# Start-up of the first layer: loading x by feature columns, splitting the first weight slab into halves, taking the operand's high and low parts straight from PSUM, and interleaving the transposes with the first product

A Trainium2 kernel in raw Bass, reviewed for correctness before it was run.

## The reference

~~~python
import math
import jax, jax.numpy as jnp
from jax import lax
import numpy as np
D_MODEL = 1024
BATCH = 1
SEQ = 512
DEPTH = 2
N_A = DEPTH // 2
N_B = DEPTH - N_A
CONV_WIDTH = 3
N_HEADS = 8
HEAD_DIM = 64
V_DIM = 2 * HEAD_DIM
D_FF = 4 * D_MODEL
Q_BLOCK = 128
EPS = 1e-6
NEG_INF = -1e30
kernel_name = "yoco_shortconv_diffattn_trunk"
def rms_norm(x, g):
    xf = x.astype(jnp.float32)
    y = xf * lax.rsqrt(jnp.mean(xf * xf, axis=-1, keepdims=True) + EPS)
    return (y * g.astype(jnp.float32)).astype(x.dtype)
def lambda_init_fn(layer_idx):
    return 0.8 - 0.6 * math.exp(-0.3 * layer_idx)
def short_conv_mixer(h, w_in, conv_w, w_out):
    bcv = h @ w_in
    b_gate, c_gate, v = jnp.split(bcv, 3, axis=-1)
    u = c_gate * v
    u = lax.conv_general_dilated(
        u, conv_w[:, None, :].astype(u.dtype),
        window_strides=(1,), padding=[(CONV_WIDTH - 1, 0)],
        dimension_numbers=("NWC", "WIO", "NWC"),
        feature_group_count=D_MODEL)
    return (b_gate * u) @ w_out
def squared_relu_mlp(h, w_up, w_down):
    a = jax.nn.relu(h @ w_up)
    return (a * a) @ w_down
def shared_kv(x, kv_norm, w_kv, k_norm):
    b, s, _ = x.shape
    kv = rms_norm(x, kv_norm) @ w_kv
    k = kv[..., :N_HEADS * 2 * HEAD_DIM].reshape(b, s, N_HEADS, 2, HEAD_DIM)
    k = rms_norm(k, k_norm)
    v = kv[..., N_HEADS * 2 * HEAD_DIM:].reshape(b, s, N_HEADS, V_DIM)
    return k, v
def diff_attention(h, k, v, w_q, q_norm, lq1, lk1, lq2, lk2, sub_norm, w_o, lam_init):
    b, s, _ = h.shape
    q = (h @ w_q).reshape(b, s, N_HEADS, 2, HEAD_DIM)
    q = rms_norm(q, q_norm)
    lam = (jnp.exp(jnp.sum(lq1.astype(jnp.float32) * lk1.astype(jnp.float32)))
           - jnp.exp(jnp.sum(lq2.astype(jnp.float32) * lk2.astype(jnp.float32)))
           + lam_init)
    scale = HEAD_DIM ** -0.5
    outs = []
    for i in range(s // Q_BLOCK):
        q_end = (i + 1) * Q_BLOCK
        qb = q[:, i * Q_BLOCK:q_end]
        kb = k[:, :q_end]
        vb = v[:, :q_end]
        sc = jnp.einsum('bqhcd,bkhcd->bhcqk', qb, kb,
                        preferred_element_type=jnp.float32) * scale
        q_pos = i * Q_BLOCK + jnp.arange(Q_BLOCK)
        k_pos = jnp.arange(q_end)
        causal = k_pos[None, :] <= q_pos[:, None]
        p = jax.nn.softmax(jnp.where(causal, sc, NEG_INF), axis=-1)
        a = p[:, :, 0] - lam * p[:, :, 1]
        outs.append(jnp.einsum('bhqk,bkhe->bqhe', a.astype(vb.dtype), vb))
    o = jnp.concatenate(outs, axis=1)
    o = rms_norm(o, sub_norm) * (1.0 - lam_init)
    return o.reshape(b, s, N_HEADS * V_DIM) @ w_o
def setup_inputs(seed: int = 0) -> dict:
    key = jax.random.key(seed)
    ks = jax.random.split(key, 24)
    f32 = jnp.float32
    def nrm(k, shape, scale):
        return jax.random.normal(k, shape, f32) * scale
    def gain(k, shape):
        return 1.0 + 0.02 * jax.random.normal(k, shape, f32)
    D = D_MODEL
    return {
        "x": jax.random.normal(ks[0], (BATCH, SEQ, D), f32),
        "a_norm": gain(ks[1], (N_A, D)),
        "a_w_in": nrm(ks[2], (N_A, D, 3 * D), D ** -0.5),
        "a_conv": nrm(ks[3], (N_A, CONV_WIDTH, D), CONV_WIDTH ** -0.5),
        "a_w_out": nrm(ks[4], (N_A, D, D), D ** -0.5),
        "kv_norm": gain(ks[5], (D,)),
        "w_kv": nrm(ks[6], (D, N_HEADS * 2 * HEAD_DIM + N_HEADS * V_DIM), D ** -0.5),
        "k_norm": gain(ks[7], (HEAD_DIM,)),
        "b_norm": gain(ks[8], (N_B, D)),
        "w_q": nrm(ks[9], (N_B, D, N_HEADS * 2 * HEAD_DIM), D ** -0.5),
        "q_norm": gain(ks[10], (N_B, HEAD_DIM)),
        "lam_q1": nrm(ks[11], (N_B, HEAD_DIM), 0.1),
        "lam_k1": nrm(ks[12], (N_B, HEAD_DIM), 0.1),
        "lam_q2": nrm(ks[13], (N_B, HEAD_DIM), 0.1),
        "lam_k2": nrm(ks[14], (N_B, HEAD_DIM), 0.1),
        "sub_norm": gain(ks[15], (N_B, V_DIM)),
        "w_o": nrm(ks[16], (N_B, N_HEADS * V_DIM, D), (N_HEADS * V_DIM) ** -0.5),
        "mlp_norm": gain(ks[17], (DEPTH, D)),
        "w_up": nrm(ks[18], (DEPTH, D, D_FF), D ** -0.5),
        "w_down": nrm(ks[19], (DEPTH, D_FF, D), D_FF ** -0.5),
    }
def reference(x, a_norm, a_w_in, a_conv, a_w_out, kv_norm, w_kv, k_norm,
              b_norm, w_q, q_norm, lam_q1, lam_k1, lam_q2, lam_k2, sub_norm,
              w_o, mlp_norm, w_up, w_down):
    k_sh = None
    v_sh = None
    for l in range(DEPTH):
        if l < N_A:
            x = x + short_conv_mixer(rms_norm(x, a_norm[l]), a_w_in[l],
                                     a_conv[l], a_w_out[l])
        else:
            j = l - N_A
            x = x + diff_attention(rms_norm(x, b_norm[j]), k_sh, v_sh, w_q[j],
                                   q_norm[j], lam_q1[j], lam_k1[j], lam_q2[j],
                                   lam_k2[j], sub_norm[j], w_o[j],
                                   lambda_init_fn(l))
        x = x + squared_relu_mlp(rms_norm(x, mlp_norm[l]), w_up[l], w_down[l])
        if l == N_A - 1:
            k_sh, v_sh = shared_kv(x, kv_norm, w_kv, k_norm)
    return x
_drawn_inputs = setup_inputs
def setup_inputs(seed=0):
    import zlib
    import numpy as np
    out = dict(_drawn_inputs(seed))
    spreads = {}
    factors = {'kv_norm': 6.849,
     'k_norm': 8.0,
     'b_norm': 8.0,
     'q_norm': 8.0,
     'lam_k1': 3.357,
     'lam_q2': 3.85,
     'lam_k2': 5.641,
     'sub_norm': 8.0,
     'mlp_norm': 2.83}
    for name, (base, spread) in spreads.items():
        noise = np.random.default_rng([zlib.crc32(name.encode()), seed]).standard_normal(out[name].shape)
        drawn = base * np.exp(spread * noise) if base else spread * noise
        out[name] = __import__('jax').numpy.asarray(drawn.astype(out[name].dtype))
    for name, factor in factors.items():
        out[name] = (out[name] * factor).astype(out[name].dtype)
    return out
~~~

## The kernel before

This version passed the check below.

Parts that the change does not touch are left out, as marked.

~~~python
import math
from contextlib import ExitStack
import concourse.bass as bass
from concourse import mybir
F32 = mybir.dt.float32
F32R = mybir.dt.float32r
BF16 = mybir.dt.bfloat16
ALU = mybir.AluOpType
ACT = mybir.ActivationFunctionType
AX_X = mybir.AxisListType.X
P = 128
T = 512
TB = T // P
D = 1024
KC = D // P
NQ = 4
H = 8
HD = 64
EPS = 1e-6
NEG = -1e30
LAM_INIT = 0.8 - 0.6 * math.exp(-0.3 * 1)
SLAB = 1024
N_PAR = 12
RAW = 2
RING = 4
AHEAD = 2
ACC = 4
BC, STAT = 6, 7
B_Q, B_AT, B_O, B_BC = 4, 5, 6, 7
HEAD_AHEAD = 2
Q_BANK = (B_AT, B_Q)
KV_BANKS = 6
K_T_AFTER = 7
WO_BANK = (B_Q, 1, 2, 3, 0, 1, 2, 3)
WO_SPLITS = ((4, 5), (), (6,), (7,), (), (), (8,), (), (9,))
N_IN, N_OUT = 24, 8
S_IN = 0
S_OUT = S_IN + N_IN
S_MLP0 = S_OUT + N_OUT
S_KV = S_MLP0 + NQ * 16
S_Q = S_KV + 16
S_WO = S_Q + H
S_MLP1 = S_WO + 8
S_END = S_MLP1 + NQ * 16
U_IN, U_OUT, U_MLP0, U_KV, U_WO, U_MLP1 = 0, 24, 32, 96, 112, 120
I_A, I_Z, I_M0, I_KV, I_Q, I_O, I_M1 = range(7)
NORM_A, NORM_M0, NORM_B, NORM_M1 = range(4)
def slot(n):
    return (n % 2) if S_Q <= n < S_WO else n % RING
def freed(n):
    if S_Q + 2 <= n < S_WO + 2:
        return n - 1
    return n - RING + 1 if n >= RING else 0
def at_start(i):
    return isinstance(i, int) and i == 0
def heads(engine, head):
    head(0, 0, None, 1, 2)
    head(1, 1, 0, 2, 3)
# ... lines 59 to 63 left out
def build(nc, x, a_norm, a_w_in, a_conv, a_w_out, kv_norm, w_kv, k_norm, b_norm, w_q, q_norm,
          lam_q1, lam_k1, lam_q2, lam_k2, sub_norm, w_o, mlp_norm, w_up, w_down, out):
    with ExitStack() as ctx:
        def sb(name, shape, dt=F32):
            return ctx.enter_context(nc.sbuf_tensor(name, shape, dt))
        def sem(name):
            return ctx.enter_context(nc.semaphore(name))
# ... lines 71 to 102 left out
        oms = sb("oms", [P, 8])
        ors = sb("ors", [P, 8])
        nmax = sb("nmax", [P, 2, 2])
        bias = sb("bias", [P, 2, 2])
        rsum = sb("rsum", [P, 2, 2])
        rinv = sb("rinv", [P, 2, 2])
        ps = ctx.enter_context(nc.psum_tensor("ps", [P, 8, T], F32))
        g_a, g_m0, g_m1, g_kv, g_b = range(5)
        mix = [work[:, i * T:(i + 1) * T] for i in range(7)]
        U0 = 2 * T
        sqb = [work[:, 6 * T - 1024 + i * T:6 * T - 1024 + (i + 1) * T] for i in range(2)]
        p_buf = [work[:, (4 + 2 * i) * T:(6 + 2 * i) * T].rearrange("p (c k) -> p c k", c=2) for i in range(2)]
        at_hi = [ah[:, 0, :].rearrange("p (j q) -> p j q", j=2), ah[:, 2:4, :].rearrange("p a (j q) -> p (a j) q", j=2)]
        at_lo = [ah[:, 1, :].rearrange("p (j q) -> p j q", j=2), ah[:, 4:6, :].rearrange("p a (j q) -> p (a j) q", j=2)]
        q_hi, q_lo = [ah[:, 6 + 2 * b, :] for b in range(2)], [ah[:, 7 + 2 * b, :] for b in range(2)]
        k_hi, k_lo = [ah[:, 10 + 2 * b, :] for b in range(2)], [ah[:, 11 + 2 * b, :] for b in range(2)]
        v_hi, v_lo = ah[:, 14, :].rearrange("p (t e) -> p t e", t=TB), ah[:, 15, :].rearrange("p (t e) -> p t e", t=TB)
        v_all = kv[:, 8:16, :].rearrange("p a b -> p (a b)").rearrange("p (t f) -> p t f", t=TB)
        x_tok = kv[:, 0:8, :].rearrange("p a b -> p (a b)").rearrange("p (t f) -> p t f", t=TB)
        k_tok = [[kv[:, 4 * g:4 * g + 4, t * P:(t + 1) * P] for t in range(TB)] for g in range(2)]
        k_sq = [work[:, i * T:(i + 1) * T] for i in range(2)]
        sq_q = [work[:, T:2 * T], work[:, 3 * T:4 * T]]
        o_sb, o_sq = work[:, 2 * T:3 * T], work[:, 3 * T:4 * T]
        h_of = [h1, h2, h1, h2, h1, h2, h1]
        s_x = [sem(f"s_x{t}") for t in range(TB)]
        s_gain_a = sem("s_gain_a")
        s_conv = sem("s_conv")
        s_par = sem("s_par")
        s_raw = [sem(f"s_raw{i}") for i in range(RAW)]
        s_whi = sem("s_whi")
        s_wlo = sem("s_wlo")
        s_used = sem("s_used")
        s_acc = sem("s_acc")
        s_zero = sem("s_zero")
        s_cst = sem("s_cst")
        s_xt = sem("s_xt")
        s_xd = sem("s_xd")
        s_xa = sem("s_xa")
        s_hi = sem("s_hi")
        s_lo = sem("s_lo")
        s_sq = sem("s_sq")
        s_add = sem("s_add")
        s_nst = sem("s_nst")
        s_nms = sem("s_nms")
        s_nrc = sem("s_nrc")
        s_nbc = sem("s_nbc")
        s_rB = sem("s_rB")
        s_mix = sem("s_mix")
        s_r = sem("s_r")
        s_ahi = sem("s_ahi")
        s_alo = sem("s_alo")
        s_lam = sem("s_lam")
        s_ksq = sem("s_ksq")
        s_ksum = sem("s_ksum")
        s_kms = sem("s_kms")
        s_krs = sem("s_krs")
        s_kn = sem("s_kn")
        s_kT = sem("s_kT")
        s_kg = sem("s_kg")
        s_qsq = sem("s_qsq")
        s_qst = sem("s_qst")
# ... lines 164 to 186 left out
        s_fT = sem("s_fT")
        s_fc = sem("s_fc")
        s_out = sem("s_out")
        win_d = a_w_in.rearrange("l (k p) c -> p (l k) c", p=P)
        wout_d = a_w_out.rearrange("l (k p) c -> p (l k) c", p=P)
        wkv_d = w_kv.rearrange("(k p) c -> p k c", p=P)
        wq_d = w_q.rearrange("l (k p) c -> p (l k) c", p=P)
        wo_d = w_o.rearrange("l (k p) c -> p (l k) c", p=P)
        up_d = [w_up[l].rearrange("(k p) c -> p k c", p=P) for l in range(2)]
        dn_d = [w_down[l].rearrange("(k p) c -> p k c", p=P) for l in range(2)]
        out_d = out.rearrange("b (t p) d -> p (b t) d", p=P)
        x_d = x.rearrange("b (t p) d -> p (b t) d", p=P)
        block = ctx.enter_context(nc.Block())
        @block.sync
        def _(sp):
            def load(n, src, off=0):
                if n >= RAW:
                    sp.wait_ge(s_wlo, off + n - RAW + 1)
                dst = w_raw[:, n % RAW, :].rearrange("p (k c) -> p k c", k=src.shape[1])
                sp.dma_start(dst, src).then_inc(s_raw[n % RAW], 16)
            def small(dst, src):
                sp.dma_start(dst, src).then_inc(s_par, 16)
            def cols(w, c):
                return w[:, :, c * P:(c + 1) * P]
            def load_x(t):
                sp.dma_start(x_tok[:, t, :], x_d[:, t, :]).then_inc(s_x[t], 16)
            for t in range(TB - 1):
                load_x(t)
            for j in range(KC):
                for i, part in enumerate((1, 2, 0)):
                    load(S_IN + 3 * j + i, cols(win_d, part * KC + j))
                    if j == 0 and i == 0:
                        load_x(TB - 1)
                    if j == 0 and i == 1:
                        with nc.allow_non_contiguous_dma(reason="conv taps: one float a feature"):
                            sp.dma_start(conv[:, :, :], a_conv.rearrange("l w (k p) -> p (l w) k", p=P)).then_inc(s_conv, 16)
                if j == 2:
                    with nc.allow_non_contiguous_dma(reason="gains: one float a feature"):
                        small(gains[:, g_m0:g_m1 + 1, :], mlp_norm.rearrange("l (k p) -> p l k", p=P))
                        small(gains[:, g_kv, :], kv_norm.rearrange("(k p) -> p k", p=P))
                        small(gains[:, g_b, :], b_norm.rearrange("l (k p) -> p (l k)", p=P))
                if j == 4:
                    with nc.allow_non_contiguous_dma(reason="gains: one float a feature"):
                        for c in range(2):
                            small(hg[c * HD:(c + 1) * HD, 0:1], q_norm.rearrange("l d -> d l"))
                            small(hg[c * HD:(c + 1) * HD, 1:2], k_norm.rearrange("(d o) -> d o", o=1))
                        small(hg[:, 2:3], sub_norm.rearrange("l d -> d l"))
                if j == 6:
                    for i, v in enumerate((lam_q1, lam_k1, lam_q2, lam_k2)):
                        small(lamv[:, i, :], v.to_broadcast([P, HD]))
            for m in range(KC):
                load(S_OUT + m, cols(wout_d, m))
            def mlp(layer, base):
                with sp.Fori(0, NQ) as q:
                    for j in range(8):
                        load(base + j, up_d[layer][:, :, bass.ds(q * D + j * P, P)], q * 16)
                    for m in range(8):
                        load(base + 8 + m, dn_d[layer][:, bass.ds(q * KC, KC), m * P:(m + 1) * P], q * 16)
# ... lines 245 to 253 left out
            for m in range(KC):
                sp.wait_ge(s_fc, m + 1)
                sp.dma_start(out_d[:, :, m * P:(m + 1) * P],
                             kv[:, m, :].rearrange("p (t c) -> p t c", t=TB)).then_inc(s_out, 16)
            sp.wait_ge(s_out, 16 * KC)
        @block.gpsimd
        def _(pool):
            nc.gpsimd.memset(ident[:], 0.0).then_inc(s_zero, 1)
            nc.gpsimd.memset(maskb[:], 0.0).then_inc(s_zero, 1)
            pool.wait_ge(s_zero, 2)
# ... lines 264 to 283 left out
            def make_q_scale(h, b):
# ... lines 285 to 287 left out
                nc.gpsimd.tensor_tensor(q_scale[:, b, :].rearrange("p (t c) -> p t c", c=2),
                                        qpw[:].rearrange("p (t c) -> p t c", c=2),
                                        rcol[:, NORM_B, :].unsqueeze(2).to_broadcast([P, TB, 2]), ALU.mult).then_inc(s_qrs, 1)
            def out_scale(h):
                pool.wait_ge(s_oms, h + 1)
                nc.gpsimd.tensor_tensor(ors[:], oms[:], mhalf[:, 0:8], ALU.pow).then_inc(s_ors, 1)
            pool.wait_ge(s_alo, 32)
            pool.wait_ge(s_used, S_KV)
            for t, b, j in zero:
                nc.gpsimd.memset(t[b][:, j, 0:P].bitcast(F32), 0.0).then_inc(s_zero, 1)
            def k_lo_part(h, b):
                pool.wait_ge(s_khi, h + 1)
                nc.gpsimd.tensor_tensor(k_lo[b], kv[:, bass.ds(h, 1), :].rearrange("p a b -> p (a b)"), k_hi[b].bitcast(F32),
                                        ALU.subtract).then_inc(s_klo, 1)
            for g in range(2):
                pool.wait_ge(s_kms, g + 1)
# ... lines 304 to 307 left out
            def v_split(h):
                pool.wait_ge(s_vhi, h + 1)
                nc.gpsimd.tensor_tensor(v_lo, v_all[:, :, bass.ds(h * P, P)], v_hi.bitcast(F32), ALU.subtract).then_inc(s_vlo, 1)
            def out_lo(h):
                pool.wait_ge(s_hi, h + (8 * I_O + 1))
                nc.gpsimd.tensor_tensor(h2[:, 1, bass.ds(h, 1), :].rearrange("p a b -> p (a b)"), o_sb,
                                        h2[:, 0, bass.ds(h, 1), :].rearrange("p a b -> p (a b)").bitcast(F32),
                                        ALU.subtract).then_inc(s_lo, 1)
            def head(h, b, prev, nxt, far):
                if nxt is not None:
# ... lines 318 to 329 left out
        def _(pe):
            def wait_slab(n, off=0):
                pe.wait_ge(s_wlo, off + n + 1)
            def wait_acc(u, off=0):
                if u >= ACC:
                    pe.wait_ge(s_acc, off + u - ACC + 1)
            def product(bank, n, src, ks, wait_chunk=None):
                s = slot(n)
                for k in ks:
# ... lines 339 to 341 left out
                        last = nc.tensor.matmul(ps[:, bank, :], w[:, s, k * P:(k + 1) * P], src(half, k),
                                                start=(k == 0 and i == 0), stop=(k == KC - 1 and i == 2))
                return last
            def operand(i):
                return lambda half, k: h_of[i][:, half, k, :]
            def chunks_of(i):
                return lambda k: pe.wait_ge(s_lo, 8 * i + k + 1)
            def dense(n, u, i, first=False):
                wait_acc(u)
                wait_slab(n)
                product(u % ACC, n, operand(i), range(KC), chunks_of(i) if first else None).then_inc(s_used, 1)
            def norm_sums(i):
                pe.wait_ge(s_add, 8 * (i + 1))
                for t in range(TB):
                    last = nc.tensor.matmul(ps[:, STAT, 2 * t:2 * t + 2], sqsum[:, t * P:(t + 1) * P], ones2[:],
                                            start=True, stop=True)
                last.then_inc(s_nst, 1)
            def spread(bank, col, done):
                for t in range(TB):
                    last = nc.tensor.matmul(ps[:, bank, t * P:(t + 1) * P], col(t), ident[:], start=True, stop=True)
                last.then_inc(done, 1)
            def norm_spread(i):
                pe.wait_ge(s_nrc, i + 1)
                spread(BC, lambda t: rcol[:, i, t:t + 1].to_broadcast([P, P]), s_nbc)
            pe.wait_ge(s_zero, 5)
            pe.wait_ge(s_cst, 5)
            for t in range(TB):
                pe.wait_ge(s_x[t], 16)
                for hf in range(2):
                    for k in range(4):
                        c = (4 * hf + k) * P
                        last = nc.tensor.transpose(ps[:, 2 * t + hf, k * P:(k + 1) * P], x_tok[:, t, c:c + P], ident[:])
                    last.then_inc(s_xt, 1)
            pe.wait_ge(s_xd, TB - 1)
            pe.wait_ge(s_xa, TB + 1)
            for n in range(N_IN):
                dense(S_IN + n, U_IN + n, I_A, n == 0)
                if n == 1:
                    norm_sums(NORM_A)
                if n == 2:
                    norm_spread(NORM_A)
            for m in range(KC):
                dense(S_OUT + m, U_OUT + m, I_Z, m == 0)
            def mlp(layer, base, ubase, inp, norm):
                def quarter(q, first=False, last=False):
                    for j in range(8):
                        wait_acc(ubase + j, q * 16)
                        wait_slab(base + j, q * 16)
                        product((ubase + j) % ACC, base + j, operand(inp), range(KC),
                                chunks_of(inp) if first and j == 0 else None).then_inc(s_used, 1)
                        if first and j == 0:
                            norm_sums(norm)
                        if first and j == 1:
                            norm_spread(norm)
                    for m in range(8):
                        wait_acc(ubase + 8 + m, q * 16)
                        wait_slab(base + 8 + m, q * 16)
                        def act_chunk(k):
                            pe.wait_ge(s_alo, q * 8 + (32 * layer + k + 1))
                        product((ubase + m) % ACC, base + 8 + m, lambda half, k: ah[:, 8 * half + k, :],
                                range(KC), act_chunk if m == 0 else None).then_inc(s_used, 1)
                        if last and layer == 1 and m >= 1:
                            final(m - 1)
# ... lines 405 to 426 left out
            for n in range(16):
# ... lines 428 to 430 left out
                for t in range(TB):
# ... lines 432 to 437 left out
                    for k2 in range(2):
                        k = 2 * kk + k2
                        if g == 0 and t == 0:
                            pe.wait_ge(s_lo, 8 * I_KV + k + 1)
                        for i, (half, w) in enumerate(((0, w_hi), (0, w_lo), (1, w_hi))):
                            last = nc.tensor.matmul(ps[:, use % KV_BANKS, :], h2[:, half, k, t * P:(t + 1) * P],
                                                    w[:, s, k2 * T:(k2 + 1) * T],
                                                    start=(k == 0 and i == 0), stop=(k == KC - 1 and i == 2))
                last.then_inc(s_used, 1)
                if n == 0:
                    norm_sums(NORM_B)
# ... lines 449 to 503 left out
            def project(h, b, ks):
                if 0 in ks:
                    pe.wait_ge(s_wlo, h + (S_Q + 1))
                    pe.wait_ge(s_qlo, h)
                    pe.wait_ge(s_qsq, h)
# ... lines 509 to 513 left out
            def head(h, b, prev, nxt, far):
# ... lines 515 to 548 left out
                if far is not None:
                    project(far, b, range(6, KC)).then_inc(s_used, 1)
                elif nxt is not None:
                    project_out(0, B_Q, range(2, 3))
# ... lines 553 to 564 left out
            wait_slab(S_Q)
            first_q(0, range(KC)).then_inc(s_used, 1)
            wait_slab(S_Q + 1)
            first_q(1, range(0, 3))
# ... lines 569 to 572 left out
            scores(0, 1, 0)
            first_q(1, range(5, KC)).then_inc(s_used, 1)
            heads(pe, head)
            pe.wait_ge(s_exp, 8 * H)
# ... lines 577 to 587 left out
            for m in range(ACC):
                project_out(m, WO_BANK[m], range(7, 8)).then_inc(s_used, 1)
            for m in range(ACC, KC):
                if m > ACC:
                    wait_acc(U_WO + m)
                wait_slab(S_WO + m)
                product(WO_BANK[m], S_WO + m, operand(I_O), range(KC)).then_inc(s_used, 1)
            mlp(1, S_MLP1, U_MLP1, I_M1, NORM_M1)
        @block.scalar
        def _(act):
            with nc.allow_non_contiguous_dma(reason="gains: one float a feature"):
                act.dma_start(gains[:, g_a, :], a_norm.rearrange("l (k p) -> p (l k)", p=P)).then_inc(s_gain_a, 16)
            def split(n, off=0):
                act.wait_ge(s_raw[n % RAW], off * (16 // RAW) + 16 * (n // RAW + 1))
                if freed(n):
                    act.wait_ge(s_used, off + freed(n))
                nc.scalar.activation(w_hi[:, slot(n), :], w_raw[:, n % RAW, :], ACT.Copy).then_inc(s_whi, 1)
            def chunk_hi(i, m, g):
                nc.scalar.activation(h_of[i][:, 0, m, :], xT[:, m, :], ACT.Copy, scale=gains[:, g, m:m + 1]).then_inc(s_hi, 1)
            def square(i, m):
                if 8 * i + m >= 2:
                    act.wait_ge(s_add, 8 * i + m - 1)
                nc.scalar.activation(sqb[m % 2], xT[:, m, :], ACT.Square).then_inc(s_sq, 1)
            def row_scales(count):
                act.wait_ge(s_nbc, count)
                nc.scalar.activation(rB[:], ps[:, BC, :], ACT.Copy).then_inc(s_rB, 1)
            for t in range(TB):
                if t == TB - 1:
                    split(0)
                    act.wait_ge(s_xt, 2 * t + 1)
                    nc.scalar.activation(xT[:, 0:4, t * P:(t + 1) * P],
                                         ps[:, 2 * t, :].rearrange("p (k q) -> p k q", k=4), ACT.Copy).then_inc(s_xa, 1)
                act.wait_ge(s_xt, 2 * t + 2)
                nc.scalar.activation(xT[:, 4:8, t * P:(t + 1) * P],
                                     ps[:, 2 * t + 1, :].rearrange("p (k q) -> p k q", k=4), ACT.Copy).then_inc(s_xa, 1)
            act.wait_ge(s_gain_a, 16)
            act.wait_ge(s_xd, TB - 1)
            act.wait_ge(s_xa, TB + 1)
            for m in range(KC):
                chunk_hi(I_A, m, g_a)
                if m == 5:
                    split(1)
            for m in range(KC):
                square(NORM_A, m)
            for n in range(N_IN):
                split(n + AHEAD)
                if n == 2:
                    row_scales(1)
                if n % 3 == 2:
                    j = n // 3
                    act.wait_ge(s_mix, 9 * (j + 1))
                    nc.scalar.activation(h2[:, 0, j, :], mix[5 + j % 2], ACT.Copy).then_inc(s_hi, 1)
            for m in range(KC):
                split(S_OUT + m + AHEAD)
                act.wait_ge(s_acc, U_OUT + m + 1)
                if m == 0:
                    act.wait_ge(s_par, 16 * N_PAR)
                chunk_hi(I_M0, m, g_m0)
                square(NORM_M0, m)
            def mlp(layer, base, ubase, count, after):
                def quarter(q, first=False, last=False):
                    for j in range(8):
                        split(base + j + AHEAD, q * 16)
                        if first and j == 1:
                            row_scales(count)
                        for jj in ((0, 1) if j == 1 else () if j == 0 else (j,)):
# ... lines 654 to 670 left out
            for n in range(16):
# ... lines 672 to 685 left out
                if n > K_T_AFTER:
# ... lines 687 to 689 left out
                    act.wait_ge(s_kT, h + 1)
                    nc.scalar.activation(kv[:, h, :], ps[:, BC + h % 2, :], ACT.Copy, scale=hgs[:, 1:2]).then_inc(s_kg, 1)
            def k_hi_part(h, b):
                nc.scalar.activation(k_hi[b], kv[:, bass.ds(h, 1), :].rearrange("p a b -> p (a b)"), ACT.Copy).then_inc(s_khi, 1)
            def take_q(h, b, bank, sq):
                nc.scalar.activation(q_hi[b], ps[:, bank, :], ACT.Copy, scale=hgs[:, 0:1]).then_inc(s_qhi, 1)
                nc.scalar.activation(sq, ps[:, bank, :], ACT.Square).then_inc(s_qsq, 1)
            act.wait_ge(s_kg, H)
            act.wait_ge(s_kT, H)
            for h in range(2):
                k_hi_part(h, h)
            act.wait_ge(s_used, S_Q + 1)
            take_q(0, 0, Q_BANK[0], sq_q[0])
            split(S_Q + 2)
# ... lines 704 to 712 left out
            def weights_hi(h, i):
# ... lines 714 to 716 left out
                nc.scalar.activation(at_hi[i // 2][:, 0:i + 1, (i % 2) * P:(i % 2 + 1) * P],
                                     ps[:, B_AT, 0:(i + 1) * P].rearrange("p (j q) -> p j q", j=i + 1), ACT.Copy).then_inc(s_Thi, 1)
            def v_split(h):
                if not at_start(h):
                    act.wait_ge(s_pv, h * 2)
                nc.scalar.activation(v_hi, v_all[:, :, bass.ds(h * P, P)], ACT.Copy).then_inc(s_vhi, 1)
            def copy_o(h):
                act.wait_ge(s_pv, h * 2 + 2)
                if at_start(h):
                    act.wait_ge(s_qst, 2)
                else:
                    act.wait_ge(s_hi, h + 8 * I_O)
                    act.wait_ge(s_lo, h + 8 * I_O)
                    act.wait_ge(s_ost, h)
                nc.scalar.activation(o_sb, ps[:, B_O, :], ACT.Copy).then_inc(s_oc, 1)
                nc.scalar.activation(o_sq, ps[:, B_O, :], ACT.Square).then_inc(s_oc, 1)
            def out_hi(h):
                act.wait_ge(s_on, h + 1)
                nc.scalar.activation(h2[:, 0, bass.ds(h, 1), :].rearrange("p a b -> p (a b)"), o_sb, ACT.Copy).then_inc(s_hi, 1)
            def next_slab(h, b):
                n = S_Q + HEAD_AHEAD + 1 + b
                off = h - b
                act.wait_ge(s_raw[n % RAW], off * 8 + 16 * (n // RAW + 1))
                act.wait_ge(s_used, off + n - 1)
                nc.scalar.activation(w_hi[:, n % 2, :], w_raw[:, n % RAW, :], ACT.Copy).then_inc(s_whi, 1)
            def head(h, b, prev, nxt, far):
                exps(h, 1, b)
# ... lines 744 to 761 left out
                if far is not None:
                    act.wait_ge(s_used, far + (S_Q + 1))
                    act.wait_ge(s_qst, far)
                    take_q(far, b, B_Q, sq_q[0])
# ... lines 766 to 768 left out
            exps(0, 0, 0)
            act.wait_ge(s_used, S_Q + 2)
            take_q(1, 1, Q_BANK[1], sq_q[1])
            heads(act, head)
# ... lines 773 to 785 left out
            def copy_out(m):
                act.wait_ge(s_fT, m + 1)
                nc.scalar.activation(kv[:, m, :], ps[:, BC + m % 2, :], ACT.Copy).then_inc(s_fc, 1)
            mlp(1, S_MLP1, U_MLP1, 3, after1)
            copy_out(KC - 1)
        @block.vector
        def _(dve):
            V = nc.vector
            mixed = [0]
            def mix_step(ins):
                mixed[0] += 1
                ins.then_inc(s_mix, 1)
                dve.wait_ge(s_mix, mixed[0])
            def split(n, off=0):
                dve.wait_ge(s_whi, off + n + 1)
                V.tensor_tensor(w_lo[:, slot(n), :], w_raw[:, n % RAW, :], w_hi[:, slot(n), :].bitcast(F32),
                                ALU.subtract).then_inc(s_wlo, 1)
            def chunk_lo(i, m, g):
                dve.wait_ge(s_hi, 8 * i + m + 1)
                V.scalar_tensor_tensor(h_of[i][:, 1, m, :], xT[:, m, :], gains[:, g, m:m + 1],
                                       h_of[i][:, 0, m, :].bitcast(F32), ALU.mult, ALU.subtract).then_inc(s_lo, 1)
            def residual(n, bank, m, off=0):
                dve.wait_ge(s_used, off + n + 1)
                V.tensor_tensor(xT[:, m, :], ps[:, bank, :], xT[:, m, :], ALU.add).then_inc(s_acc, 1)
            def mean_squares(i):
                dve.wait_ge(s_nst, i + 1)
                V.tensor_scalar(nms[:, i, :], ps[:, STAT, 0:2 * TB].rearrange("p (t c) -> p t c", c=2)[:, :, 0], 1.0 / D, EPS,
                                ALU.mult, ALU.add).then_inc(s_nms, 1)
            V.memset(ones2[:], 1.0).then_inc(s_cst, 1)
            V.memset(comp2[:], 0.0).then_inc(s_cst, 1)
            dve.wait_ge(s_cst, 2)
            V.memset(comp2[0:HD, 0:1], 1.0).then_inc(s_cst, 1)
            V.memset(comp2[HD:P, 1:2], 1.0).then_inc(s_cst, 1)
            V.memset(mix[2][:, 0:2], 0.0).then_inc(s_mix, 1)
            mixed[0] += 1
            dve.wait_ge(s_zero, 3)
            V.tensor_copy(identb[:], ident[:]).then_inc(s_cst, 1)
            for t in range(TB - 1):
                dve.wait_ge(s_xt, 2 * t + 1)
                V.tensor_copy(xT[:, 0:4, t * P:(t + 1) * P],
                              ps[:, 2 * t, :].rearrange("p (k q) -> p k q", k=4)).then_inc(s_xd, 1)
            split(0)
            dve.wait_ge(s_gain_a, 16)
            dve.wait_ge(s_xd, TB - 1)
            dve.wait_ge(s_xa, TB + 1)
            for m in range(KC):
                chunk_lo(I_A, m, g_a)
                if m == 5:
                    split(1)
            for m in range(KC):
                dve.wait_ge(s_sq, m + 1)
                if m == 0:
                    V.tensor_copy(sqsum, sqb[0]).then_inc(s_add, 1)
                else:
                    V.tensor_tensor(sqsum, sqsum, sqb[m % 2], ALU.add).then_inc(s_add, 1)
                dve.wait_ge(s_add, m + 1)
            cr, u, t0, br = mix[0], work[:, U0:U0 + T + 2], mix[1], mix[4]
            for n in range(N_IN):
                if n == 0:
                    split(AHEAD)
                    mean_squares(NORM_A)
                    split(1 + AHEAD)
                    split(2 + AHEAD)
                    dve.wait_ge(s_rB, 1)
                    dve.wait_ge(s_conv, 16)
                elif n > 2:
                    split(n + AHEAD)
                j = n // 3
                acc = ps[:, (U_IN + n) % ACC, :]
                dve.wait_ge(s_used, n + 1)
                if n % 3 == 0:
                    V.tensor_tensor(cr, acc, rB[:], ALU.mult).then_inc(s_acc, 1)
                    dve.wait_ge(s_acc, n + 1)
                    mix_step(V.tensor_tensor(cr, cr, rB[:], ALU.mult))
                elif n % 3 == 1:
                    V.tensor_tensor(u[:, 2:T + 2], acc, cr, ALU.mult).then_inc(s_acc, 1)
                    dve.wait_ge(s_acc, n + 1)
                    mix_step(V.tensor_scalar(t0, u[:, 0:T], conv[:, 0, j:j + 1], None, ALU.mult))
                    mix_step(V.scalar_tensor_tensor(t0, u[:, 1:T + 1], conv[:, 1, j:j + 1], t0, ALU.mult, ALU.add))
                    mix_step(V.scalar_tensor_tensor(t0, u[:, 2:T + 2], conv[:, 2, j:j + 1], t0, ALU.mult, ALU.add))
                else:
                    V.tensor_tensor(br, acc, rB[:], ALU.mult).then_inc(s_acc, 1)
                    dve.wait_ge(s_acc, n + 1)
                    if j >= 2:
                        dve.wait_ge(s_hi, 8 * I_Z + j - 1)
                    z = mix[5 + j % 2]
                    V.tensor_tensor(z, br, t0, ALU.mult).then_inc(s_mix, 9 * (j + 1) - mixed[0])
                    mixed[0] = 9 * (j + 1)
                    dve.wait_ge(s_mix, mixed[0])
                    dve.wait_ge(s_hi, 8 * I_Z + j + 1)
                    V.tensor_tensor(h2[:, 1, j, :], z, h2[:, 0, j, :].bitcast(F32), ALU.subtract).then_inc(s_lo, 1)
            for m in range(KC):
                split(S_OUT + m + AHEAD)
# ... lines 879 to 883 left out
            def mlp(layer, base, ubase, norm, scales, after):
                def unit(j, q):
                    c = 32 * layer + j + 1
                    dve.wait_ge(s_used, q * 16 + base + j + 1)
                    if not (at_start(q) and layer == 0 and j < 2):
                        dve.wait_ge(s_ahi, q * 8 + c - 2)
                    V.scalar_tensor_tensor(mix[j % 2], ps[:, (ubase + j) % ACC, :], 0.0, rB[:], ALU.max, ALU.mult).then_inc(s_r, 1)
                    dve.wait_ge(s_r, q * 8 + c)
                    V.tensor_tensor(mix[2], mix[j % 2], mix[j % 2], ALU.mult).then_inc(s_acc, 1)
                    dve.wait_ge(s_acc, q * 16 + ubase + j + 1)
                    dve.wait_ge(s_ahi, q * 8 + c)
                    V.tensor_tensor(ah[:, 8 + j, :], mix[2], ah[:, j, :].bitcast(F32), ALU.subtract).then_inc(s_alo, 1)
                def quarter(q, first=False, last=False):
                    for j in range(8):
# ... lines 898 to 919 left out
            def lambda_and_gains():
                for i in range(2):
                    V.tensor_tensor_reduce(out=lamp[:], in0=lamv[:, 2 * i, :], in1=lamv[:, 2 * i + 1, :], scale=1.0, scalar=0.0,
                                           op0=ALU.mult, op1=ALU.add, accum_out=lams[:, i:i + 1]).then_inc(s_cst, 1)
                    dve.wait_ge(s_cst, 6 + i)
                for i, c in enumerate((HD ** -0.5, 1.0, 1.0 - LAM_INIT)):
                    V.tensor_scalar(hgs[:, i:i + 1], hg[:, i:i + 1], c, None, ALU.mult).then_inc(s_cst, 1)
                dve.wait_ge(s_lam, 1)
                V.tensor_tensor(lams[:, 4:5], lams[:, 3:4], lams[:, 2:3], ALU.subtract).then_inc(s_cst, 1)
                dve.wait_ge(s_cst, 11)
                V.tensor_scalar(lams[:, 5:6], lams[:, 4:5], -LAM_INIT, None, ALU.add).then_inc(s_cst, 1)
            for n in range(16):
# ... lines 932 to 938 left out
                if n in (4, 8):
# ... lines 940 to 944 left out
                    dve.wait_ge(s_ksum, 4 * (g + 1))
                    V.tensor_scalar(k_ms[:, g, :], k_ms[:, g, :], 1.0 / HD, EPS, ALU.mult, ALU.add).then_inc(s_kms, 1)
                if n in (6, 10):
                    g = (n - 6) // 4
                    dve.wait_ge(s_krs, g + 1)
                    for t in range(TB):
                        k_heads = k_tok[g][t].rearrange("p h (c d) -> p h c d", d=HD)
                        scale = k_rs[:, g, t * 8:(t + 1) * 8].rearrange("p (h c) -> p h c", c=2)
                        V.tensor_tensor(k_heads, k_heads, scale.unsqueeze(3).to_broadcast([P, 4, 2, HD]),
                                        ALU.mult).then_inc(s_kn, 1)
                if n % 4 == 3:
                    g = n // 4
                    dve.wait_ge(s_nrc, NORM_B + 1)
                    dve.wait_ge(s_used, S_KV + n + 1)
                    for t in range(TB):
                        to, bank = v_all[:, t, (g - 2) * T:(g - 1) * T], ps[:, (4 * g + t) % KV_BANKS, :]
                        if g < 2:
                            to, bank = k_tok[g][t], bank.rearrange("p (h d) -> p h d", h=4)
                        V.tensor_scalar(to, bank, rcol[:, NORM_B, t:t + 1], None,
                                        ALU.mult).then_inc(s_acc, 1)
            V.scalar_tensor_tensor(r2[:], rcol[:, NORM_B, :], 1.0 / HD, rcol[:, NORM_B, :], ALU.mult, ALU.mult).then_inc(s_cst, 1)
            dve.wait_ge(s_cst, 13)
            def head_ms(h, b, bank, at):
# ... lines 968 to 970 left out
                V.tensor_tensor(qms[:, b, :].rearrange("p (t c) -> p t c", c=2),
                                ps[:, bank, at:at + 8].rearrange("p (t c) -> p t c", c=2),
                                r2[:].unsqueeze(2).to_broadcast([P, TB, 2]), ALU.mult).then_inc(s_qms, 1)
                dve.wait_ge(s_qms, h * 2 + 1)
                V.tensor_scalar(qms[:, b, :], qms[:, b, :], EPS, None, ALU.add).then_inc(s_qms, 1)
# ... lines 976 to 1068 left out
_INS = ["x", "a_norm", "a_w_in", "a_conv", "a_w_out", "kv_norm", "w_kv", "k_norm", "b_norm", "w_q", "q_norm",
        "lam_q1", "lam_k1", "lam_q2", "lam_k2", "sub_norm", "w_o", "mlp_norm", "w_up", "w_down"]
def kernel(**inputs):
# ... lines 1072 to 1076 left out
    for name in _INS:
        a = np.ascontiguousarray(inputs[name])
        arrays[f"in_{name}"] = a
        args.append(nc.dram_tensor(f"in_{name}", a.shape, mybir.dt.from_np(a.dtype), kind="ExternalInput").ap())
    out = nc.dram_tensor("out_x", (1, T, D), F32, kind="ExternalOutput").ap()
# ... lines 1082 to 1085 left out
~~~

## The change

The change shortens the time before the first useful matmul. x arrives in four column pairs and slab 0 in two halves, so each feature chunk can be transposed into its own PSUM bank as it lands. ScalarE and VectorE form the high and low parts directly from that bank, while the copy into `xT` comes later. TensorE starts accumulating slab 0 into bank 0 chunk by chunk, between transposes.

~~~diff
--- before.py
+++ after.py
@@ -30,8 +30,9 @@
 HEAD_AHEAD = 2
 Q_BANK = (B_AT, B_Q)
 KV_BANKS = 6
 K_T_AFTER = 7
+X_BANK = (4, 5, 6, 7, 2, 3, 4, 5)
 WO_BANK = (B_Q, 1, 2, 3, 0, 1, 2, 3)
 WO_SPLITS = ((4, 5), (), (6,), (7,), (), (), (8,), (), (9,))
 N_IN, N_OUT = 24, 8
 S_IN = 0
@@ -123,9 +124,12 @@
         k_sq = [work[:, i * T:(i + 1) * T] for i in range(2)]
         sq_q = [work[:, T:2 * T], work[:, 3 * T:4 * T]]
         o_sb, o_sq = work[:, 2 * T:3 * T], work[:, 3 * T:4 * T]
         h_of = [h1, h2, h1, h2, h1, h2, h1]
-        s_x = [sem(f"s_x{t}") for t in range(TB)]
+        s_x = [sem(f"s_x{c2}") for c2 in range(KC // 2)]
+        s_w0 = sem("s_w0")
+        s_w0hi = sem("s_w0hi")
+        s_w0lo = sem("s_w0lo")
         s_gain_a = sem("s_gain_a")
         s_conv = sem("s_conv")
         s_par = sem("s_par")
         s_raw = [sem(f"s_raw{i}") for i in range(RAW)]
@@ -135,9 +139,8 @@
         s_acc = sem("s_acc")
         s_zero = sem("s_zero")
         s_cst = sem("s_cst")
         s_xt = sem("s_xt")
-        s_xd = sem("s_xd")
         s_xa = sem("s_xa")
         s_hi = sem("s_hi")
         s_lo = sem("s_lo")
         s_sq = sem("s_sq")
@@ -207,18 +210,24 @@
             def small(dst, src):
                 sp.dma_start(dst, src).then_inc(s_par, 16)
             def cols(w, c):
                 return w[:, :, c * P:(c + 1) * P]
-            def load_x(t):
-                sp.dma_start(x_tok[:, t, :], x_d[:, t, :]).then_inc(s_x[t], 16)
-            for t in range(TB - 1):
-                load_x(t)
+            def load_x(c2):
+                two = slice(c2 * 2 * P, (c2 + 1) * 2 * P)
+                sp.dma_start(x_tok[:, :, two], x_d[:, :, two]).then_inc(s_x[c2], 16)
+            load_x(0)
+            sp.dma_start(w_raw[:, 0, 0:4 * P].rearrange("p (k c) -> p k c", k=4),
+                         win_d[:, 0:4, KC * P:(KC + 1) * P]).then_inc(s_w0, 16)
+            load_x(1)
+            sp.dma_start(w_raw[:, 0, 4 * P:8 * P].rearrange("p (k c) -> p k c", k=4),
+                         win_d[:, 4:8, KC * P:(KC + 1) * P]).then_inc(s_raw[0], 16)
+            load_x(2)
+            load_x(3)
             for j in range(KC):
                 for i, part in enumerate((1, 2, 0)):
-                    load(S_IN + 3 * j + i, cols(win_d, part * KC + j))
-                    if j == 0 and i == 0:
-                        load_x(TB - 1)
-                    if j == 0 and i == 1:
+                    if j or i:
+                        load(S_IN + 3 * j + i, cols(win_d, part * KC + j))
+                    if j == 0 and i == 2:
                         with nc.allow_non_contiguous_dma(reason="conv taps: one float a feature"):
                             sp.dma_start(conv[:, :, :], a_conv.rearrange("l w (k p) -> p (l w) k", p=P)).then_inc(s_conv, 16)
                 if j == 2:
                     with nc.allow_non_contiguous_dma(reason="gains: one float a feature"):
@@ -362,21 +371,41 @@
                 last.then_inc(done, 1)
             def norm_spread(i):
                 pe.wait_ge(s_nrc, i + 1)
                 spread(BC, lambda t: rcol[:, i, t:t + 1].to_broadcast([P, P]), s_nbc)
+            def transpose_x(c):
+                pe.wait_ge(s_x[c // 2], 16)
+                if c >= 6:
+                    pe.wait_ge(s_xa, c - 5)
+                    pe.wait_ge(s_lo, c - 5)
+                for t in range(TB):
+                    last = nc.tensor.transpose(ps[:, X_BANK[c], t * P:(t + 1) * P], x_tok[:, t, c * P:(c + 1) * P], ident[:])
+                last.then_inc(s_xt, 1)
+            def first_slab(k):
+                if k == 0:
+                    pe.wait_ge(s_w0lo, 1)
+                if k == 4:
+                    wait_slab(S_IN)
+                return product(0, S_IN, operand(I_A), (k,), chunks_of(I_A))
             pe.wait_ge(s_zero, 5)
             pe.wait_ge(s_cst, 5)
-            for t in range(TB):
-                pe.wait_ge(s_x[t], 16)
-                for hf in range(2):
-                    for k in range(4):
-                        c = (4 * hf + k) * P
-                        last = nc.tensor.transpose(ps[:, 2 * t + hf, k * P:(k + 1) * P], x_tok[:, t, c:c + P], ident[:])
-                    last.then_inc(s_xt, 1)
-            pe.wait_ge(s_xd, TB - 1)
-            pe.wait_ge(s_xa, TB + 1)
-            for n in range(N_IN):
-                dense(S_IN + n, U_IN + n, I_A, n == 0)
+            for c in range(4):
+                transpose_x(c)
+            for k in range(2):
+                first_slab(k)
+            for c in range(4, 6):
+                transpose_x(c)
+            for k in range(2, 4):
+                first_slab(k)
+            for c in range(6, KC):
+                transpose_x(c)
+            for k in range(4, KC):
+                last = first_slab(k)
+            last.then_inc(s_used, 1)
+            for n in range(1, N_IN):
+                if n == 2:
+                    pe.wait_ge(s_xa, KC)
+                dense(S_IN + n, U_IN + n, I_A)
                 if n == 1:
                     norm_sums(NORM_A)
                 if n == 2:
                     norm_spread(NORM_A)
@@ -610,24 +639,30 @@
                 nc.scalar.activation(sqb[m % 2], xT[:, m, :], ACT.Square).then_inc(s_sq, 1)
             def row_scales(count):
                 act.wait_ge(s_nbc, count)
                 nc.scalar.activation(rB[:], ps[:, BC, :], ACT.Copy).then_inc(s_rB, 1)
-            for t in range(TB):
-                if t == TB - 1:
-                    split(0)
-                    act.wait_ge(s_xt, 2 * t + 1)
-                    nc.scalar.activation(xT[:, 0:4, t * P:(t + 1) * P],
-                                         ps[:, 2 * t, :].rearrange("p (k q) -> p k q", k=4), ACT.Copy).then_inc(s_xa, 1)
-                act.wait_ge(s_xt, 2 * t + 2)
-                nc.scalar.activation(xT[:, 4:8, t * P:(t + 1) * P],
-                                     ps[:, 2 * t + 1, :].rearrange("p (k q) -> p k q", k=4), ACT.Copy).then_inc(s_xa, 1)
+            def x_hi(c):
+                act.wait_ge(s_xt, c + 1)
+                nc.scalar.activation(h1[:, 0, c, :], ps[:, X_BANK[c], :], ACT.Copy, scale=gains[:, g_a, c:c + 1]).then_inc(s_hi, 1)
+            def x_copy(c):
+                nc.scalar.activation(xT[:, c, :], ps[:, X_BANK[c], :], ACT.Copy).then_inc(s_xa, 1)
             act.wait_ge(s_gain_a, 16)
-            act.wait_ge(s_xd, TB - 1)
-            act.wait_ge(s_xa, TB + 1)
-            for m in range(KC):
-                chunk_hi(I_A, m, g_a)
-                if m == 5:
-                    split(1)
+            x_hi(0)
+            act.wait_ge(s_w0, 16)
+            nc.scalar.activation(w_hi[:, 0, 0:4 * P], w_raw[:, 0, 0:4 * P], ACT.Copy).then_inc(s_w0hi, 1)
+            x_hi(1)
+            x_hi(2)
+            act.wait_ge(s_raw[0], 16)
+            nc.scalar.activation(w_hi[:, 0, 4 * P:8 * P], w_raw[:, 0, 4 * P:8 * P], ACT.Copy).then_inc(s_whi, 1)
+            x_hi(3)
+            x_copy(0)
+            x_copy(1)
+            for c in range(4, KC):
+                x_hi(c)
+            split(1)
+            for c in (4, 5, 2, 3, 6, 7):
+                x_copy(c)
+            act.wait_ge(s_xa, KC)
             for m in range(KC):
                 square(NORM_A, m)
             for n in range(N_IN):
                 split(n + AHEAD)
@@ -819,20 +854,25 @@
             V.memset(mix[2][:, 0:2], 0.0).then_inc(s_mix, 1)
             mixed[0] += 1
             dve.wait_ge(s_zero, 3)
             V.tensor_copy(identb[:], ident[:]).then_inc(s_cst, 1)
-            for t in range(TB - 1):
-                dve.wait_ge(s_xt, 2 * t + 1)
-                V.tensor_copy(xT[:, 0:4, t * P:(t + 1) * P],
-                              ps[:, 2 * t, :].rearrange("p (k q) -> p k q", k=4)).then_inc(s_xd, 1)
-            split(0)
+            def x_lo(c):
+                dve.wait_ge(s_hi, c + 1)
+                V.scalar_tensor_tensor(h1[:, 1, c, :], ps[:, X_BANK[c], :], gains[:, g_a, c:c + 1],
+                                       h1[:, 0, c, :].bitcast(F32), ALU.mult, ALU.subtract).then_inc(s_lo, 1)
             dve.wait_ge(s_gain_a, 16)
-            dve.wait_ge(s_xd, TB - 1)
-            dve.wait_ge(s_xa, TB + 1)
-            for m in range(KC):
-                chunk_lo(I_A, m, g_a)
-                if m == 5:
-                    split(1)
+            x_lo(0)
+            dve.wait_ge(s_w0hi, 1)
+            V.tensor_tensor(w_lo[:, 0, 0:4 * P], w_raw[:, 0, 0:4 * P], w_hi[:, 0, 0:4 * P].bitcast(F32),
+                            ALU.subtract).then_inc(s_w0lo, 1)
+            x_lo(1)
+            x_lo(2)
+            dve.wait_ge(s_whi, 1)
+            V.tensor_tensor(w_lo[:, 0, 4 * P:8 * P], w_raw[:, 0, 4 * P:8 * P], w_hi[:, 0, 4 * P:8 * P].bitcast(F32),
+                            ALU.subtract).then_inc(s_wlo, 1)
+            for c in range(3, KC):
+                x_lo(c)
+            split(1)
             for m in range(KC):
                 dve.wait_ge(s_sq, m + 1)
                 if m == 0:
                     V.tensor_copy(sqsum, sqb[0]).then_inc(s_add, 1)
~~~

## The check

The check is the build for the chip, then a run in the instruction-level simulator with its race detector on. The run must end, and the outputs must be finite and agree with the reference within bounds. The ways it can end:

A. it passes
B. a data race: two accesses to the same memory (SBUF, PSUM or DRAM) that nothing orders, a PSUM bank conflict among them
C. a semaphore race: a wait that different increments can meet, or an increment or clear that is not ordered with a wait and can change what the wait sees
D. deadlock or hang: instructions wait on each other for ever, whether the build finds the cycle, the simulator stops, or the run times out
E. NaN or inf turns up in an output or on the way
F. wrong values: finite, but they differ from the reference by more than the check allows
G. a read of memory that was never written or still holds another tile's data, or an access out of bounds
H. the build refuses the kernel: no space, an operand or instruction that the hardware rules do not allow, or a check of the builder such as low-precision accumulation
I. the chip stops the program with an error

## The review, before the run

**PSUM banks.** `X_BANK = (4, 5, 6, 7, 2, 3, 4, 5)`; slab 0 accumulates in bank 0, which no transpose touches.
- Bank 4 is rewritten by chunk 6 and bank 5 by chunk 7. The guards are `pe.wait_ge(s_xa, c - 5)` and `pe.wait_ge(s_lo, c - 5)`, so 1 and 1, then 2 and 2. The first two `s_xa` increments are `x_copy(0)` and `x_copy(1)`. `s_lo` 1 and 2 are `x_lo(0)` and `x_lo(1)`, each of which waited for its `x_hi`. All three readers are covered.
- Banks 2 and 3 are reused by units 2 and 3. `if n == 2: pe.wait_ge(s_xa, KC)` covers the copies, and `s_lo` reached 8 in `first_slab(7)`.
- Bank 7 (STAT) is written by `norm_sums` at n == 1, before that wait. It needs `s_add` 8, hence all squares, which follow `act.wait_ge(s_xa, KC)`. So `x_copy(3)` is done.
- Bank 6 (BC) is written after n == 2. Safe.

**Least trusted place.** `x_copy(c)` on ScalarE and `x_lo(c)` on VectorE read one bank, and nothing orders them. The Trainium skill's PSUM page says two engines reading one bank and quadrant at once collide on silicon. In the simulator, two reads are no data race unless it models that collision.

In program order `x_copy(0)` follows `x_hi(3)`, and `x_copy(4)` follows `x_hi(7)` and `split(1)`, so VectorE should be past those banks. The old code appears to do the same: `take_q` reads a bank a second time for Square, and `project` waits for both `s_qlo` and `s_qsq`. That suggests two unordered readers, though the `q_lo` code is not shown.

**Slab 0 halves.**
- First half: `s_w0` → ScalarE `s_w0hi` → VectorE `s_w0lo` → PE at k == 0.
- Second half: `s_raw[0]` 16 → `s_whi` 1 → `s_wlo` 1 → PE at k == 4.
- The columns `KC * P:(KC + 1) * P` are those of part 1, j = 0, as before.
- `load(2)` overwrites `w_raw[:, 0, :]` after `s_wlo` 1. That increment is on VectorE's second-half instruction. The first-half read is earlier in the same in-order engine, so it is complete too.
- `split(2)` needs `s_raw[0]` 32, which is 16 from the half plus 16 from `load(2)`. `load(2)` cannot satisfy the earlier wait for 16, because it is issued only after that wait has passed.

**Counts.** `s_hi` and `s_lo` are still 8 each for I_A. `s_xt` is 8 and `s_xa` is 8. `s_used` gains one for slab 0 and one per slab 1 to 23, so 24 in total. `s_whi` and `s_wlo` still gain one per slab, so later waits are unchanged. Every visible use of `s_xd` is gone.

**Deadlock.**
- PE runs transposes 0–3, then slab chunks 0 and 1, which need `s_w0lo` and `s_lo` 2. ScalarE and VectorE supply these from `s_gain_a`, `s_xt` 1 and 2, and `s_w0`.
- Transposes 4 and 5 follow, then chunks 2 and 3 with `s_lo` 4, from `x_hi(3)`.
- Transposes 6 and 7 need `s_xa` 2, and both copies precede `x_hi(4)` on ScalarE. Its `x_hi(4)` wait for `s_xt` 5 depends only on chunks 0 and 1.
- SP issues all of x and slabs 0 and 1 without waiting. `load(2)` waits for `s_wlo` 1, which does not depend on the taps, so moving the tap DMA behind it is harmless.

**Accumulation.** `product(0, S_IN, ..., (k,), ...)` starts only at k == 0 and stops only at k == 7. Transposes go to other banks, so bank 0's written-bits survive.

**Layout and numerics.** Four token transposes fill one bank as [feature, 512 tokens], which matches `xT[:, c, :]`. The high and low parts use the same gain and formula as `chunk_hi` and `chunk_lo`. `x_lo` has one PSUM input. All eight chunks are copied before the squares, and ScalarE waits on its own `s_xa` first.

**Builder rules.** DMA rows are contiguous in the last dim. Two more semaphores are used in net.

Chances: A 83, B 10, C 1, D 2, E 0.5, F 1, G 1, H 1, I 0.5.
Forecast: A.

## The result

The version failed with a data race.

~~~text
PsumBankConflict: PSUM bank conflict (core 0): Activation READ(ps) and the earlier DVE READ(ps) both use PSUM bank 4, partitions 0-31, and nothing orders them: the earlier instruction is DVE instruction #7 and engine Activation is only synchronized with DVE instructions through #6. Two engines may not access one 2048-byte PSUM bank within the same 32-partition quadrant at the same time, reads included and whether or not their bytes overlap (here partitions 0-127 on DVE and 0-127 on Activation): the bank is one single-ported RAM per partition and the hardware does not arbitrate. On trn2 the NEFF runs to completion and NRT reports TRAINIUM_NC_ERROR_TYPE_PSUM_COLLISION (NRT_EXEC_COMPLETED_WITH_ERR, code 1004), a colliding read can return corrupted data and a colliding Activation or DVE write is mostly dropped; measured for every pairing of a PE write, an Activation read or write and a DVE read or write in one block, clean across quadrants and across banks. Order the two with a semaphore wait, or put them on different banks. (neuron-cc's scheduler fences such pairs, in a pass concourse does not run; Tile serializes the accesses to each PSUM bank.)
Prior Instruction I-7361 : DVE TensorScalarPtr wait:S[s_hi]>=1 out=[dt.float32r@h1_set+4096:[[8192, 128], [1, 512]]] in=[dt.float32@ps_set+2048:[[4096, 128], [1, 512]], dt.float32@gains_set:[[40, 128], [1, 1]], dt.float32@h1_set:[[8192, 128], [1, 512]]] op0=AluOpType.mult reverse0=False op1=AluOpType.subtract reverse1=False apply_transpose=False is_tensor_scalar_addr=False is_scalar_tensor_tensor=True is_tensor_tensor_scan=False negate_second_output=False  update:S[s_lo]++1
Current Instruction I-6032 : ACT Activation out=[dt.float32@xT_set:[[4096, 128], [1, 512]]] in=[dt.float32@ps_set+2048:[[4096, 128], [1, 512]], 0, 1, 0] func=ActivationFunctionType.Copy  update:S[s_xa]++1
~~~

## The repair

A later version passed the same check. Against the failing version:

~~~diff
--- before.py
+++ after.py
@@ -638,18 +638,19 @@
                     act.wait_ge(s_add, 8 * i + m - 1)
                 nc.scalar.activation(sqb[m % 2], xT[:, m, :], ACT.Square).then_inc(s_sq, 1)
             def row_scales(count):
                 act.wait_ge(s_nbc, count)
                 nc.scalar.activation(rB[:], ps[:, BC, :], ACT.Copy).then_inc(s_rB, 1)
             def x_hi(c):
                 act.wait_ge(s_xt, c + 1)
                 nc.scalar.activation(h1[:, 0, c, :], ps[:, X_BANK[c], :], ACT.Copy, scale=gains[:, g_a, c:c + 1]).then_inc(s_hi, 1)
             def x_copy(c):
+                act.wait_ge(s_lo, c + 1)
                 nc.scalar.activation(xT[:, c, :], ps[:, X_BANK[c], :], ACT.Copy).then_inc(s_xa, 1)
             act.wait_ge(s_gain_a, 16)
             x_hi(0)
             act.wait_ge(s_w0, 16)
             nc.scalar.activation(w_hi[:, 0, 0:4 * P], w_raw[:, 0, 0:4 * P], ACT.Copy).then_inc(s_w0hi, 1)
             x_hi(1)
             x_hi(2)
             act.wait_ge(s_raw[0], 16)
             nc.scalar.activation(w_hi[:, 0, 4 * P:8 * P], w_raw[:, 0, 4 * P:8 * P], ACT.Copy).then_inc(s_whi, 1)
~~~

## Why

**The fault.** ScalarE and VectorE both read the same PSUM bank for each chunk of x, and for most chunks no semaphore orders the later pair of reads.

- VectorE reads the bank in `x_lo(c)`: `V.scalar_tensor_tensor(h1[:, 1, c, :], ps[:, X_BANK[c], :], ...)`. It waits for `s_hi` c + 1, so it follows `x_hi(c)`, and it raises `s_lo`.
- ScalarE reads the bank again in `x_copy(c)`: `nc.scalar.activation(xT[:, c, :], ps[:, X_BANK[c], :], ACT.Copy).then_inc(s_xa, 1)`. It has no wait.

**How the message arises.** The reported pair is `x_lo(0)` and `x_copy(0)`. Both input addresses are `ps_set+2048`, and 2048 / 512 = 4, which is `X_BANK[0]`. The DVE instruction waits for `S[s_hi]>=1`.

VectorE's instructions before it are the memsets of `ones2` and `comp2`, the two half-memsets of `comp2`, the memset of `mix[2]` and the copy into `identb`. That is six, so `x_lo(0)` is #7.

ScalarE knows of the first six because PE waits `pe.wait_ge(s_cst, 5)` before the transposes, the `identb` copy gives the fifth count, and `x_hi` waits for `s_xt`. Up to `x_copy(0)`, ScalarE waits only on `s_gain_a`, `s_xt` 1 to 4, `s_w0` and `s_raw[0]`. PE raises those four `s_xt` counts before its first wait on `s_lo`. No path therefore leads from `x_lo(0)` to `x_copy(0)`.

**Other pairs, from the code.** The run names only the first.
- `x_copy(1)` is open in the same way.
- `x_copy(2)` and `x_copy(3)` come after `x_hi(7)`. `x_hi(7)` follows a transpose that PE issues after `first_slab(3)`, which is handed the waits for `s_lo` up to 4. The call itself stands in lines left out, but if it is made there, these two copies are ordered indirectly.
- `x_copy(4)` to `x_copy(7)` are open. PE waits for `s_lo` 5 and above only after its last transpose, and `split(1)` waits on `s_raw[1]` alone.

**Why the earlier version passed.** There the high and low parts were built from `xT` in SBUF. The visible PSUM copies at start-up gave each bank one reader: VectorE took banks 0, 2 and 4, and ScalarE took 1, 3, 5, 6 and 7.

**The repair.** It adds one line, `act.wait_ge(s_lo, c + 1)`, inside `x_copy`. At this stage `s_lo` is raised only by `x_lo`, in order, so c + 1 means that `x_lo(c)` has finished reading. This orders all eight pairs and is a cure: the two reads can no longer overlap. For chunks 2 and 3 it probably repeats an order already present.

It closes no cycle. After VectorE's start-up waits on `s_cst` and `s_zero`, every `x_lo(c)` needs at most the `x_hi` calls up to c, `s_gain_a` and the two slab-half increments, and ScalarE issues what it owes of these before the copy that waits. The later version passed. Nothing in the repair is unrelated to the fault.

**What is not settled.** The time the added wait costs is not shown, nor whether the two reads would in fact have overlapped in time.

## On a chip

Yes, whenever the two reads overlap: the Trainium skill's PSUM page reports that a ScalarE read and a VectorE read in one bank and quadrant raise `PSUM_COLLISION`, end with status 1004 and mostly return wrong data, which here would enter `xT` or the low half of `h1`. Whether they overlap in this kernel depends on timing that no run shows.

## The review in hindsight

The review found the exact pair and called it the least trusted place: "`x_copy(c)` on ScalarE and `x_lo(c)` on VectorE read one bank, and nothing orders them." It even cited the page that counts read against read as a collision, and then forecast A.

It doubted whether the simulator models that collision, although the check lists "a PSUM bank conflict among them" under B. Two further steps talked it out of the finding. First, "`x_copy(0)` follows `x_hi(3)` ... so VectorE should be past those banks" turns ScalarE's own program order into an order on VectorE. Listing the waits ahead of `x_copy(0)` would have closed the question: `s_gain_a`, `s_xt` 1 to 4, `s_w0`, `s_raw[0]`, and none of them depends on `x_lo(0)`.

Second, "The old code appears to do the same" was an inference. In `take_q` both reads are on ScalarE, and the waits on `s_qlo` and `s_qsq` show at most that the `q_lo` work and the Square are done before `project` goes on. They say nothing of how the readers are ordered with each other. A closer precedent was visible: the removed start-up loops gave each bank a single reader.

The checks of bank reuse, counts and deadlock held up. "All three readers are covered" is right for PE overwriting banks 4 and 5, but that is a different edge from reader against reader.

## What to carry to other kernels

When a change makes two engines read one PSUM bank directly where they used to read an SBUF copy, treat read against read as a hazard and look for a semaphore between the two readers. A guard that makes the next writer wait for both readers does not order those readers with each other. To test an order, list the waits the later engine has passed and follow each back to its source; being later in its own program, or probably later in time, is not an edge.
